# A change to a kernel

A Trainium2 kernel in Tile for eight cores. Each change is traced through the code before it is run; then its result is given, and at the end why.

## The inputs

From the reference program:

~~~python
D_MODEL = 1024
BATCH = 1
SEQ = 256
DEPTH = 2
D_MIX = D_MODEL
N_ATTN_HEADS = 8
HEAD_DIM = 64
D_ATTN = N_ATTN_HEADS * HEAD_DIM
D_LRU = D_MIX - D_ATTN
N_LRU_BLOCKS = 8
LRU_BLOCK = D_LRU // N_LRU_BLOCKS
CONV_WIDTH = 4
LRU_C = 8.0
DILATED_PATTERNS = ((128, 1), (512, 4), (2048, 16))
N_BUCKETS = 32
MAX_DISTANCE = 2048
D_IN = 3 * D_ATTN + 2 * D_LRU
D_FF_DENSE = 2816
N_EXPERTS = 8
TOP_K = 2
D_FF_EXPERT = 3584
N_DENSE = (DEPTH + 1) // 2
N_MOE = DEPTH // 2
DEEPNORM_ALPHA = (2.0 * DEPTH) ** 0.25
DEEPNORM_BETA = (8.0 * DEPTH) ** -0.25
LN_EPS = 1e-5
RMS_EPS = 1e-6
NEG_INF = -1e30
kernel_name = 'hybrid_rglru_dilated_attn_moe'
f32 = jnp.float32
_drawn_inputs = setup_float32
def setup_float32(seed: int = 0) -> dict:
    key = jax.random.key(0)
    ks = jax.random.split(key, 24)
    nrm = lambda k, shape, scale: jax.random.normal(k, shape, f32) * scale
    a0 = jax.random.uniform(ks[9], (DEPTH, D_LRU), f32, minval=0.9, maxval=0.999)
    s0 = a0 ** (1.0 / LRU_C)
    return {
        'x': nrm(ks[0], (BATCH, SEQ, D_MODEL), 1.0),
        'w_in': nrm(ks[1], (DEPTH, D_MODEL, D_IN), D_MODEL ** -0.5),
        'conv_w': nrm(ks[2], (DEPTH, CONV_WIDTH, 1, D_LRU), CONV_WIDTH ** -0.5),
        'conv_b': nrm(ks[3], (DEPTH, D_LRU), 0.01),
        'w_a': nrm(ks[4], (DEPTH, N_LRU_BLOCKS, LRU_BLOCK, LRU_BLOCK), LRU_BLOCK ** -0.5),
        'b_a': nrm(ks[5], (DEPTH, D_LRU), 0.01),
        'w_x': nrm(ks[6], (DEPTH, N_LRU_BLOCKS, LRU_BLOCK, LRU_BLOCK), LRU_BLOCK ** -0.5),
        'b_x': nrm(ks[7], (DEPTH, D_LRU), 0.01),
        'lru_lambda': jnp.log(s0) - jnp.log1p(-s0),
        'rel_bias': nrm(ks[8], (N_BUCKETS, N_ATTN_HEADS), 0.5),
        'g_attn': 1.0 + nrm(ks[10], (DEPTH, D_ATTN), 0.02),
        'g_lru': 1.0 + nrm(ks[11], (DEPTH, D_LRU), 0.02),
        'w_out': nrm(ks[12], (DEPTH, D_MIX, D_MODEL), D_MIX ** -0.5 * DEEPNORM_BETA),
        'ln1_g': 1.0 + nrm(ks[13], (DEPTH, D_MODEL), 0.02),
        'ln1_b': nrm(ks[14], (DEPTH, D_MODEL), 0.01),
        'ln2_g': 1.0 + nrm(ks[15], (DEPTH, D_MODEL), 0.02),
        'ln2_b': nrm(ks[16], (DEPTH, D_MODEL), 0.01),
        'ffn_w_gate': nrm(ks[17], (N_DENSE, D_MODEL, D_FF_DENSE), D_MODEL ** -0.5),
        'ffn_w_up': nrm(ks[18], (N_DENSE, D_MODEL, D_FF_DENSE), D_MODEL ** -0.5),
        'ffn_w_down': nrm(ks[19], (N_DENSE, D_FF_DENSE, D_MODEL), D_FF_DENSE ** -0.5 * DEEPNORM_BETA),
        'router_w': nrm(ks[20], (N_MOE, D_MODEL, N_EXPERTS), D_MODEL ** -0.5),
        'moe_w_gate': nrm(ks[21], (N_MOE, N_EXPERTS, D_MODEL, D_FF_EXPERT), D_MODEL ** -0.5),
        'moe_w_up': nrm(ks[22], (N_MOE, N_EXPERTS, D_MODEL, D_FF_EXPERT), D_MODEL ** -0.5),
        'moe_w_down': nrm(ks[23], (N_MOE, N_EXPERTS, D_FF_EXPERT, D_MODEL), D_FF_EXPERT ** -0.5 * DEEPNORM_BETA),
    }
def setup_float32(seed=0):
    import zlib
    import numpy as np
    out = dict(_drawn_inputs(seed))
    spreads = {}
    factors = {'b_a': 22.949, 'b_x': 8.0, 'g_attn': 6.386, 'g_lru': 11.953}
    for name, (base, spread) in spreads.items():
        noise = np.random.default_rng([zlib.crc32(name.encode()), seed]).standard_normal(out[name].shape)
        drawn = base * np.exp(spread * noise) if base else spread * noise
        out[name] = __import__('jax').numpy.asarray(drawn.astype(out[name].dtype))
    for name, factor in factors.items():
        out[name] = (out[name] * factor).astype(out[name].dtype)
    return out
def setup_inputs():
    return {k: jnp.asarray(v).astype(jnp.bfloat16) for k, v in setup_float32(0).items()}
~~~

## The kernel

This version passes the check below. Parts that the changes do not touch are left out, as marked.

~~~python
import numpy as np
import ml_dtypes
import concourse.bass as bass
from concourse import mybir
BF = mybir.dt.bfloat16
F32 = mybir.dt.float32
AF = mybir.ActivationFunctionType
OP = mybir.AluOpType
AX = mybir.AxisListType
M8 = ("core_a", "core_b", "hbm")
G = [list(range(8))]
ALPHA = 4.0 ** 0.25
# ... lines 13 to 38 left out
def _consts():
# ... lines 40 to 47 left out
    lc = np.where(ok, np.log(np.maximum(c, 1)), -1e30).astype(np.float32)[None]
    bf = ml_dtypes.bfloat16
    big = np.zeros((128, 1024), np.float32)
# ... lines 51 to 57 left out
    big[0:16:2, 900:901] = 1
    return dict(big=big.astype(bf), lc=lc, anti=np.eye(128, dtype=np.float32)[::-1].copy(), sel=_sel().astype(bf))
# ... lines 60 to 62 left out
    s[1::2, 128:] = 1 / 512
    return s
def kernel(tc, ins, outs):
# ... lines 66 to 76 stand in the diff
            tc.tile_pool(name="dr", bufs=1, space=bass.MemoryType.DRAM) as dp:
        def bank(i, dt=F32):
            n = 512 if dt == F32 else 1024
            return pp.tile([128, n], dt, name=f"bk{i}", tag=f"b{i}")
        def tl(shape, dt, tag, bufs=1):
            return kp.tile(shape, dt, name=tag, tag=tag, bufs=bufs)
        def slot():
            return sp.tile([128, 11264], BF, name="slot", tag="slot")
        def big():
            return tl([128, 5120], BF, "big", 2)
        def coll(pairs):
            with tc.collective(replica_groups=G, shared_outs=[o for o, _, _ in pairs], sems=1) as cc:
                inc = 0
                for o, i, kw in pairs:
                    inc += cc.remote_dma_broadcast_einops(o, i, remote_sem=cc.sems[0], **kw)
# ... lines 92 to 137 stand in the diff
        V.tensor_tensor(out=rr[:], in0=b6[0:1, 0:384], in1=lc[:], op=OP.add)
        rrd = dp.tile([1, 384], F32, name="rrd")
        S.dma_start(out=rrd[:], in_=rr[:])
# ... lines 141 to 149 stand in the diff
        pieces = []
        def add_piece(dst, src_):
            pieces.append((dst, src_))
        for wt, nm in ((fg, "ffn_w_gate"), (fu, "ffn_w_up")):
            s_ = ins[nm][0].rearrange("(k p) f -> p k f", p=128)
            for k in (0, 4):
                add_piece(wt[:, k:k + 4], s_[:, k:k + 4])
        add_piece(fd[:, 0:2, :], ins["ffn_w_down"][0, 0:256].rearrange("(k p) d -> p k d", p=128))
        add_piece(fd[0:96, 2, :], ins["ffn_w_down"][0, 256:352])
        wsl = {}
        def expert_pieces(e):
            t = slot()
            gu_ = t[:, 0:7168].rearrange("p (k f) -> p k f", k=8)
            dn = t[:, 7168:11264].rearrange("p (k d) -> p k d", k=4)
            wsl[e] = (gu_, dn)
            for m, nm in ((0, "moe_w_gate"), (448, "moe_w_up")):
                s_ = ins[nm][0, e].rearrange("(k p) f -> p k f", p=128)
                for k in (0, 4):
                    add_piece(gu_[:, k:k + 4, m:m + 448], s_[:, k:k + 4])
            s_ = ins["moe_w_down"][0, e]
# ... lines 170 to 175 stand in the diff
                d_ = SY.dma_start(out=dst, in_=s_)
                if dep is not None:
                    tc.add_manual_dep(d_.ins, dep.ins.name, mybir.DependencyInfo(mybir.DependencyClass.Sync, mybir.DependencyReason.DATA))
        eps6 = kp.tile([128, 1], F32, name="eps6")
        V.memset(eps6[:], 1e-6)
        pb = bank(7, BF)
        T.transpose(pb[:, 0:96], prm[:, :], ident[0:96, 0:96])
# ... lines 183 to 199 stand in the diff
        T.matmul(b6[:, 0:256], lhsT=anti[:], rhs=tp[:], start=True, stop=True)
        toep = kp.tile([128, 256], F32, name="toep")
        V.tensor_copy(toep[:], b6[:, 0:256])
        xT0 = tl([128, 8, 256], BF, "xa", 2)
        for a in range(2):
            for h in range(2):
                b = bank(a * 2 + h, BF)
                for k in range(4):
                    T.transpose(b[:, k * 128:(k + 1) * 128], x_tok[:, a, (h * 4 + k) * 128:(h * 4 + k + 1) * 128], ident)
# ... lines 209 to 215 stand in the diff
            b = bank(7)
            for k in range(8):
                T.matmul(b[:, 0:64], lhsT=meanc, rhs=zs[:, k].rearrange("p a t -> p (a t)"), start=(k == 0), stop=(k == 7))
            st = tl([128, 4, 32], F32, "st")
            S.activation(st[:, 2], b[:, 0:32], AF.Square)
            V.scalar_tensor_tensor(out=st[:, 2], in0=b[:, 32:64], scalar=1e-5, in1=st[:, 2], op0=OP.add, op1=OP.subtract)
            S.activation(st[:, 3], st[:, 2], AF.Sqrt)
            o = 32 + 32 * which + 8 * l
            gg = pr[:, o:o + 8].unsqueeze(2).to_broadcast([128, 8, 32])
            bb = pr[:, o + 16:o + 24].unsqueeze(2).to_broadcast([128, 8, 32])
            V.tensor_tensor(out=z[:], in0=z[:], in1=b[:, 0:32].unsqueeze(1).to_broadcast([128, 8, 32]), op=OP.subtract)
            V.reciprocal(st[:, 1], st[:, 3])
            zg = tl([128, 8, 32], F32, "zg")
            V.tensor_tensor(out=zg[:], in0=z[:], in1=gg, op=OP.mult)
            V.tensor_tensor(out=zg[:], in0=zg[:], in1=st[:, 1:2].to_broadcast([128, 8, 32]), op=OP.mult)
            xb = tl([128, 8, 32], BF, "xb", 2)
            V.tensor_tensor(out=xb[:], in0=zg[:], in1=bb, op=OP.add)
            xn = tl([128, 8, 32], F32, "xn", 2)
            P.tensor_tensor(out=xn[:], in0=zg[:], in1=bb, op=OP.add)
            return xn, xb
        def gather_x(xb):
            xa = tl([128, 8, 8, 32], BF, "xa", 2)
            coll([(xa[:], xb[:], dict(repeat="R p k t -> S p k R t"))])
# ... lines 239 to 281 stand in the diff
            V.tensor_tensor(out=sm[:, 128:384], in0=sc[:, 128:384], in1=toep[:, :], op=OP.add)
            V.tensor_reduce(out=mx[:, 0:1], in_=sm[:, 0:128], axis=AX.X, op=OP.max, negate=True)
# ... lines 284 to 324 stand in the diff
            ssq = tl([2, 256], BF, "ssq")
            S.copy(ssq[:], b[0:2, 0:256])
            ya = tl([128, 8, 256], BF, "ya")
            sa = tl([16, 32], BF, "sa")
            coll([(ya[:], y[:], dict(repeat="R p f -> S p R f"))])
            coll([(sa[:], ssq[:].rearrange("p (s t) -> p s t", s=8), dict(rearrange="R p S f -> S (R p) f"))])
            ab = bank(0)
            bb2 = bank(1)
            first = None
            for r_ in range(8):
                mm = T.matmul(ab[:, 0:256], lhsT=wo[l][0:64, r_, :], rhs=ya[0:64, r_, :], start=(r_ == 0), stop=(r_ == 7))
                first = first or mm
# ... lines 337 to 341 left out
            ma = tl([128, 8, 2, 32], BF, "ma")
            coll([(ma[:], mt[:], dict(rearrange="R p S h t -> S p R h t"))])
            sb = bank(2)
            for h in range(2):
                T.matmul(sb[:, h * 32:(h + 1) * 32], lhsT=sel[:, h * 128:(h + 1) * 128], rhs=sa[:], start=True, stop=True)
            rs = tl([128, 2, 32], F32, "rs")
            S.activation(rs[:], sb[:, 0:64].rearrange("p (a t) -> p a t", a=2), AF.Sqrt, bias=eps6[:])
            V.reciprocal(rs[:], rs[:])
            xs = tl([128, 8, 32], F32, "xs")
            S.mul(xs[:], xown[:], ALPHA)
            z = tl([128, 8, 32], F32, "z")
# ... lines 353 to 366 stand in the diff
        xa = gather_x(xb)
# ... lines 368 to 391 stand in the diff
        S.mul(xs[:], xn[:], ALPHA)
        b = bank(0)
        first = None
        for r_ in range(8):
            mm = T.matmul(b[:, 0:256], lhsT=ident, rhs=yr[:, r_, :], start=(r_ == 0), stop=(r_ == 7))
            first = first or mm
        expert_pieces(4)
        issue(3, first)
        z = tl([128, 8, 32], F32, "z")
        V.scalar_tensor_tensor(out=z[:].rearrange("p k t -> p (k t)"), in0=b[:, 0:256], scalar=0.5, in1=xs[:].rearrange("p k t -> p (k t)"), op0=OP.mult, op1=OP.add)
        xn, xb = layernorm(0, 1, z)
        S.activation(warm[0:64, 0:1], xb[0:64, 0, 0:1], AF.Exp, scale=0.0)
        xa = gather_x(xb)
        rhs1 = lambda k, xa=xa: xa[:, k]
# ... lines 406 to 418 stand in the diff
        for k in range(8):
            T.matmul(lb[0:32, 0:8], lhsT=xn[:, k, :], rhs=rwf[:, k, :], start=(k == 0), stop=(k == 7))
        lg = kp.tile([32, 8], F32, name="lg")
# ... lines 422 to 447 stand in the diff
        pos = b[:, 0:16].rearrange("p (a e) -> p a e", a=2)
        first = T.matmul(pos, lhsT=tri, rhs=rt[:, :, 0:8], start=True, stop=False, skip_group_check=True)
        T.matmul(pos[:, 1], lhsT=ones, rhs=rt[:, 0, 0:8], start=False, stop=False, skip_group_check=True)
        for a in range(2):
            T.matmul(pos, lhsT=ones, rhs=rt[:, a, 8:16].unsqueeze(1).to_broadcast([128, 2, 8]), start=False, stop=(a == 1), skip_group_check=True)
        expert_pieces(5)
        issue(40, first)
        b2 = bank(2)
        for a in range(2):
            T.matmul(b2[0:1, 0:16], lhsT=ones[:, 0:1], rhs=rt[:, a, 0:16], start=(a == 0), stop=(a == 1))
        ps1 = kp.tile([128, 2, 8], F32, name="ps1")
        V.scalar_tensor_tensor(out=ps1[:], in0=pos, scalar=1.0, in1=rt[:, :, 0:8], op0=OP.add, op1=OP.mult)
        p8 = kp.tile([128, 2, 8], F32, name="p8")
        for a in range(2):
            V.max(p8[:, a], ps1[:, a])
        pmt = tl([128, 2, 2, 512], BF, "ya")
        pm, pt_ = pmt[:, 0], pmt[:, 1]
# ... lines 465 to 473 stand in the diff
                b = bank(pbk[c % 2][hh])
                for k in range(4):
# ... lines 476 to 499 stand in the diff
            par[0] += 1
            g, u = bank(2 * o), bank(2 * o + 1)
            for i in range(7):
                dst = g[:, i * 128:(i + 1) * 128] if i < 4 else u[:, (i - 4) * 128:(i - 3) * 128]
# ... lines 504 to 510 stand in the diff
            S.activation(sg[0:64, 3], g[0:64, 3], AF.Silu)
            V.tensor_tensor(out=he[0:64, 0], in0=sg[0:64, 0], in1=g[64:128, 3], op=OP.mult)
            V.tensor_tensor(out=he[64:128, 0:3], in0=sg[64:128, 0:3], in1=u[0:64, 0:3], op=OP.mult)
            V.tensor_tensor(out=he[0:64, 1:4], in0=sg[0:64, 1:4], in1=u[64:128, 0:3], op=OP.mult)
            return he, o
        def down(e, win, he, o):
            gu_, dn = wsl[e]
            for hh in range(2):
                b = bank(4 + 2 * o + hh)
# ... lines 520 to 533 stand in the diff
        for e in range(8):
            win = slice(0, 128) if e == 0 else bass.ds(val(8 + e), 128)
            cur = (e, win) + up(e, win)
# ... lines 537 to 548 stand in the diff
                cw_ = kp.tile([128, 4], F32, name="cw_")
                wcm = tl([128, 2, 1024], BF, "av")
                wm = wcm[:, 0].rearrange("p (a j) -> p a j", a=2)
                cm = wcm[:, 1].rearrange("p (j t) -> p j t", j=4)
# ... lines 553 to 559 stand in the diff
                    P.tensor_tensor(out=wm[:, a], in0=wm[:, a], in1=pt_[:, a], op=OP.add)
                for a in range(2):
                    b = bank(4 + 2 * (par[0] % 2) + a, BF)
                    for j in range(4):
# ... lines 564 to 570 stand in the diff
        b = bank(0)
        ys = tl([128, 4, 128], BF, "uc")
        for j in range(4):
            for r_ in range(8):
                T.matmul(b[:, j * 128:(j + 1) * 128], lhsT=yr[:, r_, j * 128:(j + 1) * 128], rhs=ident, start=(r_ == 0), stop=(r_ == 7))
        V.tensor_copy(ys[:], b[:, 0:512].rearrange("p (j d) -> p j d", j=4))
        b = bank(1)
        for j in range(4):
            T.matmul(b[:, 0:256], lhsT=ys[:, j], rhs=cm[:, j], start=(j == 0), stop=(j == 3))
        ft = kp.tile([128, 8, 2, 16], BF, name="ft")
        V.tensor_copy(ft[:].rearrange("p s a t -> p a s t"), b[:, 0:256].rearrange("p (a s t) -> p a s t", a=2, s=8))
        fa = kp.tile([128, 8, 32], BF, name="fa")
        coll([(fa[:], ft[:].rearrange("p s a t -> p s (a t)"), dict(rearrange="R p S f -> S p R f"))])
        z = tl([128, 8, 32], F32, "z")
# ... lines 585 to 595 stand in the diff
~~~

## The check

Each version is built for the chip and then run in the instruction-level simulator with its race detector on. The run must end, and the outputs must be finite and agree with the reference within bounds. A version can fail by a data race, a semaphore race, a deadlock, NaN or inf, wrong values, a read of memory that it has not written, or a refusal by the build. The simulator fills memory that was never written with NaN and refuses most reads of bytes that still belong to an earlier tile. Tile gives a tile its slot at its first write; tiles of one tag take their slots in the order in which the code first writes them, while other ready work may be reordered; a deadlock over slots is found when the kernel is built.

## Change 1, to the kernel above

~~~diff
--- before.py
+++ after.py
@@ -66,11 +66,11 @@
     nc = tc.nc
     V, S, P, T, SY = nc.vector, nc.scalar, nc.gpsimd, nc.tensor, nc.sync
     out = outs[0]
-    pid = nc.partition_id()
     cst = _consts()
     cd = {k: nc.inline_tensor(v, name="c_" + k) for k, v in cst.items()}
     dram = lambda t: t if isinstance(t, bass.AP) else t.ap()
     L = slice(64, 128)
+    H = slice(0, 64)
     with tc.sbuf_pool(name="keep", bufs=1) as kp, \
             tc.tile_pool(name="slots", bufs=6) as sp, \
             tc.psum_pool(name="ps", bufs=1) as pp, \
@@ -92,46 +92,58 @@
                 cc.wait_inc(cc.sems[0], inc, acquire=[o for o, _, _ in pairs])
         x_tok = tl([128, 2, 1024], BF, "xtok")
         SY.dma_start(out=x_tok[:], in_=ins["x"][0].rearrange("(a p) d -> p a d", p=128))
-        cb_ = kp.tile([128, 1024], BF, name="cb_")
-        S.dma_start(out=cb_[:], in_=dram(cd["big"]))
-        ident, meanc, ones, tri = (cb_[:, i * 128:(i + 1) * 128] for i in range(4))
-        ohc, ind = cb_[0:32, 512:896], cb_[:, 896:898]
-        rb = kp.tile([32, 1], BF, name="rb")
-        S.dma_start(out=rb[:], in_=ins["rel_bias"][:, :])
-        lc = tl([1, 384], F32, "gl")
-        S.dma_start(out=lc[:], in_=dram(cd["lc"]))
+        pid = nc.partition_id()
+        idt = kp.tile([128, 128], BF, name="idt")
+        ident = idt[:]
+        S.dma_start(out=ident, in_=dram(cd["big"])[:, 0:128])
+        wz = kp.tile([128, 512], BF, name="wz")
+        V.memset(wz[:], 0.0)
+        def warmup(n, b=7, cols=512):
+            t = bank(b)
+            for _ in range(n):
+                T.matmul(t[:, 0:cols], lhsT=wz[:, 0:128], rhs=wz[:, 0:cols], start=True, stop=True)
+        warmup(9)
+        wt0 = big()
         sa_ = slot()
         sb_ = slot()
-        wi = [sb_[:, l * 2560:(l + 1) * 2560].rearrange("p (k b c) -> p k b c", k=8, b=5) for l in range(2)]
+        wi = [t[:, 0:2560].rearrange("p (k b c) -> p k b c", k=8, b=5) for t in (wt0, sb_)]
         wo = [sb_[:, 5120 + l * 1024:6144 + l * 1024].rearrange("p (r d) -> p r d", r=8) for l in range(2)]
         def load_wi(l):
             s_ = ins["w_in"][l].rearrange("(k p) (b c) -> p k b c", p=128, c=512)
-            for n, pos in ((0, 0), (3, 1), (1, 2), (4, 3), (2, 4)):
-                SY.dma_start(out=wi[l][:, :, pos, :], in_=s_[:, :, n, bass.ds(pid * 64, 64)])
+            for k in range(0, 8, 4):
+                SY.dma_start(out=wi[l][:, k:k + 4], in_=s_[:, k:k + 4, :, bass.ds(pid * 64, 64)])
         def load_wo(l):
             s_ = ins["w_out"][l].rearrange("(h r c) d -> h c r d", h=2, r=8)
             SY.dma_start(out=wo[l][0:64], in_=s_[0])
             SY.dma_start(out=wo[l][64:128], in_=s_[1])
         load_wi(0)
+        rb = kp.tile([32, 1], BF, name="rb")
+        P.dma_start(out=rb[:], in_=ins["rel_bias"][:, :])
         prm = kp.tile([96, 128], BF, name="prm")
-        P.memset(prm[:], 0.0)
-        P.dma_start(out=prm[0:8, 64:128], in_=ins["conv_w"].rearrange("l k o c -> (l k o) c"))
+        V.memset(prm[:], 0.0)
+        P.dma_start(out=prm[0:8, 0:64], in_=ins["conv_w"].rearrange("l k o c -> (l k o) c"))
         for j, k in enumerate(("conv_b", "b_a", "b_x", "lru_lambda")):
-            P.dma_start(out=prm[8 + 2 * j:10 + 2 * j, 64:128], in_=ins[k][:, :])
+            P.dma_start(out=prm[8 + 2 * j:10 + 2 * j, 0:64], in_=ins[k][:, :])
+        lc = tl([1, 384], F32, "gl")
+        S.dma_start(out=lc[:], in_=dram(cd["lc"]))
+        cb_ = kp.tile([128, 896], BF, name="cb_")
+        S.dma_start(out=cb_[:], in_=dram(cd["big"])[:, 128:1024])
+        meanc, ones, tri = (cb_[:, i * 128:(i + 1) * 128] for i in range(3))
+        ohc, ind = cb_[0:32, 384:768], cb_[:, 768:770]
+        anti = kp.tile([128, 128], F32, name="anti")
+        S.dma_start(out=anti[:], in_=dram(cd["anti"]))
         P.dma_start(out=prm[16:18, 0:64], in_=ins["g_attn"][:, bass.ds(pid * 64, 64)])
         P.dma_start(out=prm[16:18, 64:128], in_=ins["g_lru"][:, bass.ds(pid * 64, 64)])
         wax = []
         for l in range(2):
-            w = kp.tile([128, 2, 64], BF, name=f"wax{l}")
-            S.dma_start(out=w[64:128, 0, :], in_=ins["w_a"][l, 0])
-            S.dma_start(out=w[64:128, 1, :], in_=ins["w_x"][l, 0])
+            w = kp.tile([64, 2, 64], BF, name=f"wax{l}")
+            P.dma_start(out=w[:, 0, :], in_=ins["w_a"][l, 0])
+            P.dma_start(out=w[:, 1, :], in_=ins["w_x"][l, 0])
             wax.append(w)
         for j, k in enumerate(("ln1_g", "ln1_b", "ln2_g", "ln2_b")):
             P.dma_start(out=prm[32 + 16 * j:48 + 16 * j, :], in_=ins[k].rearrange("l (r c) -> (l r) c", c=128))
         sel = kp.tile([16, 256], BF, name="sel")
-        S.dma_start(out=sel[:], in_=dram(cd["sel"]))
-        anti = kp.tile([128, 128], F32, name="anti")
-        S.dma_start(out=anti[:], in_=dram(cd["anti"]))
+        P.dma_start(out=sel[:], in_=dram(cd["sel"]))
         b6 = bank(6)
         T.matmul(b6[0:1, 0:384], lhsT=rb[:], rhs=ohc, start=True, stop=True)
         rr = tl([1, 384], F32, "av")
@@ -141,9 +153,8 @@
         tp = tl([128, 256], F32, "uc")
         ra = rrd[:]
         S.dma_start(out=tp[:], in_=bass.AP(ra.tensor, ra.offset, [[1, 128], [1, 256]]))
-        load_wo(0)
         rw = kp.tile([128, 8, 8], BF, name="rw")
-        S.dma_start(out=rw[:], in_=ins["router_w"][0].rearrange("(k p) e -> p k e", p=128))
+        P.dma_start(out=rw[:], in_=ins["router_w"][0].rearrange("(k p) e -> p k e", p=128))
         fg = sa_[:, 0:2816].rearrange("p (k f) -> p k f", k=8)
         fu = sa_[:, 2816:5632].rearrange("p (k f) -> p k f", k=8)
         fd = sa_[:, 5632:8704].rearrange("p (k d) -> p k d", k=3)
@@ -170,6 +181,7 @@
             add_piece(dn[:, 0:2], s_[0:256].rearrange("(k p) d -> p k d", p=128))
             add_piece(dn[:, 2], s_[256:384])
             add_piece(dn[0:64, 3], s_[384:448])
+            P.memset(dn[64:128, 3], 0.0)
         def issue(n, dep=None):
             for _ in range(min(n, len(pieces))):
                 dst, s_ = pieces.pop(0)
@@ -183,17 +195,17 @@
         pr = kp.tile([128, 96], F32, name="pr")
         V.tensor_copy(pr[:], pb[:, 0:96])
         lru = kp.tile([128, 8, 2], F32, name="lru")
-        lam = pr[L, 14:16]
-        V.tensor_scalar(out=lru[L, 3], in0=lam, scalar1=-1.0, scalar2=None, op0=OP.mult)
-        V.tensor_tensor(out=lru[L, 4], in0=lru[L, 3], in1=lam, op=OP.min)
-        S.activation(lru[L, 5], lru[L, 4], AF.Exp)
-        S.activation(lru[L, 6], lru[L, 5], AF.Ln, bias=1.0)
+        lam = pr[H, 14:16]
+        V.tensor_scalar(out=lru[H, 3], in0=lam, scalar1=-1.0, scalar2=None, op0=OP.mult)
+        V.tensor_tensor(out=lru[H, 4], in0=lru[H, 3], in1=lam, op=OP.min)
+        S.activation(lru[H, 5], lru[H, 4], AF.Exp)
+        S.activation(lru[H, 6], lru[H, 5], AF.Ln, bias=1.0)
         warm = kp.tile([128, 2], F32, name="warm")
-        S.activation(warm[L, :], lru[L, 6], AF.Exp)
-        V.scalar_tensor_tensor(out=lru[L, 7], in0=lru[L, 3], scalar=0.0, in1=lru[L, 6], op0=OP.max, op1=OP.add)
-        V.tensor_scalar(out=lru[L, 0], in0=lru[L, 7], scalar1=-4.0, scalar2=None, op0=OP.mult)
-        V.tensor_scalar(out=lru[L, 1], in0=pr[L, 10:12], scalar1=0.5, scalar2=None, op0=OP.mult)
-        V.tensor_scalar(out=lru[L, 2], in0=pr[L, 12:14], scalar1=0.5, scalar2=None, op0=OP.mult)
+        S.activation(warm[H, :], lru[H, 6], AF.Exp)
+        V.scalar_tensor_tensor(out=lru[H, 7], in0=lru[H, 3], scalar=0.0, in1=lru[H, 6], op0=OP.max, op1=OP.add)
+        V.tensor_scalar(out=lru[H, 0], in0=lru[H, 7], scalar1=-4.0, scalar2=None, op0=OP.mult)
+        V.tensor_scalar(out=lru[H, 1], in0=pr[H, 10:12], scalar1=0.5, scalar2=None, op0=OP.mult)
+        V.tensor_scalar(out=lru[H, 2], in0=pr[H, 12:14], scalar1=0.5, scalar2=None, op0=OP.mult)
         gl2 = kp.tile([128, 2], F32, name="gl2")
         V.tensor_scalar(out=gl2[L, :], in0=pr[L, 16:18], scalar1=0.5, scalar2=None, op0=OP.mult)
         b6 = bank(6)
@@ -209,7 +221,7 @@
                 (V.tensor_copy if h else S.copy)(xT0[:, h * 4:(h + 1) * 4, a * 128:(a + 1) * 128], b[:, 0:512].rearrange("p (k t) -> p k t", k=4))
         xo = tl([128, 8, 32], F32, "xn", 2)
         V.tensor_copy(xo[:], xT0[:, :, bass.ds(pid * 32, 32)])
-        def layernorm(l, which, z, dep=None):
+        def layernorm(l, which, z):
             zs = tl([128, 8, 2, 32], BF, "zs")
             S.copy(zs[:, :, 0, :], z[:])
             V.tensor_tensor(out=zs[:, :, 1, :], in0=z[:], in1=z[:], op=OP.mult)
@@ -239,43 +251,45 @@
             return xa
         def mixer(l, rhs, tok, xown, nstream):
             w = wi[l]
-            qu, kg, vv = bank(0), bank(1), bank(2)
+            ug, qk, vv = bank(0), bank(1), bank(2)
             first = None
-            for (bk, blk) in ((qu, 0), (kg, 1)):
+            for (bk, blk) in ((ug, 3), (qk, 0)):
                 for k in range(8):
-                    lw = w[:, k, 2 * blk:2 * blk + 2, :].rearrange("p b c -> p (b c)")
+                    lw = w[:, k, blk:blk + 2, :].rearrange("p b c -> p (b c)")
                     mm = T.matmul(bk[:, 0:256], lhsT=lw, rhs=rhs(k), start=(k == 0), stop=(k == 7))
                     first = first or mm
             issue(nstream[0], first)
             for a in range(2):
                 for k in range(8):
-                    T.matmul(vv[:, a * 64:(a + 1) * 64], lhsT=tok(k, a), rhs=w[:, k, 4, :], start=(k == 0), stop=(k == 7))
+                    T.matmul(vv[:, a * 64:(a + 1) * 64], lhsT=tok(k, a), rhs=w[:, k, 2, :], start=(k == 0), stop=(k == 7))
+            uc = tl([64, 256], F32, "uc")
+            ub = tl([64, 256], BF, "ub")
+            cw = lambda j: pr[H, 4 * l + j:4 * l + j + 1]
+            S.activation(uc[:], ug[H, 0:256], AF.Identity, bias=pr[H, 8 + l:9 + l], scale=cw(3))
+            for s in (1, 2):
+                V.scalar_tensor_tensor(out=uc[:, s:256], in0=ug[H, 0:256 - s], scalar=cw(3 - s), in1=uc[:, s:256], op0=OP.mult, op1=OP.add)
+            S.copy(ub[:, 0:3], uc[:, 0:3])
+            V.scalar_tensor_tensor(out=ub[:, 3:256], in0=ug[H, 0:253], scalar=cw(0), in1=uc[:, 3:256], op0=OP.mult, op1=OP.add)
+            ri = bank(4)
+            T.matmul(ri[H, 0:256], lhsT=wax[l][:, 0, :], rhs=ub[:], start=True, stop=True)
+            T.matmul(ri[H, 256:512], lhsT=wax[l][:, 1, :], rhs=ub[:], start=True, stop=True)
+            gl = tl([128, 3, 256], F32, "gl")
+            gp = ug[L, 0:256]
+            S.activation(gl[L, 0], gp, AF.Square)
             q = tl([64, 256], BF, "q")
             kk = tl([64, 256], BF, "k")
             v = tl([128, 2, 64], BF, "v")
-            uc = tl([128, 256], F32, "uc")
-            cw = lambda j: pr[L, 4 * l + j:4 * l + j + 1]
-            S.activation(uc[L, :], qu[L, 0:256], AF.Identity, bias=pr[L, 8 + l:9 + l], scale=cw(3))
-            S.activation(q[:], qu[0:64, 0:256], AF.Copy, scale=0.125)
-            for s in (1, 2, 3):
-                V.scalar_tensor_tensor(out=uc[L, s:256], in0=qu[L, 0:256 - s], scalar=cw(3 - s), in1=uc[L, s:256], op0=OP.mult, op1=OP.add)
-            S.copy(kk[:], kg[0:64, 0:256])
-            ub = tl([128, 256], BF, "ub")
-            S.copy(ub[L, :], uc[L, :])
-            V.tensor_copy(v[:], vv[:, 0:128].rearrange("p (a c) -> p a c", a=2))
+            S.activation(q[:], qk[H, 0:256], AF.Copy, scale=0.125)
+            V.tensor_copy(kk[:], qk[L, 0:256])
             sc = bank(3)
             T.matmul(sc[:, 0:128], lhsT=q[:, 0:128], rhs=kk[:, 0:128], start=True, stop=True)
             T.matmul(sc[:, 128:384], lhsT=q[:, 128:256], rhs=kk[:, :], start=True, stop=True)
-            ri = bank(4)
-            T.matmul(ri[L, 0:256], lhsT=wax[l][L, 0, :], rhs=ub[L, :], start=True, stop=True)
-            T.matmul(ri[L, 256:512], lhsT=wax[l][L, 1, :], rhs=ub[L, :], start=True, stop=True)
-            th = tl([128, 2, 256], F32, "th")
+            th = tl([64, 2, 256], F32, "th")
             av = tl([128, 4, 256], F32, "av")
-            S.activation(th[L, 0], ri[L, 0:256], AF.Tanh, bias=lru[L, 1, l:l + 1], scale=0.5)
-            c0 = lru[L, 0, l:l + 1]
-            S.activation(av[L, 0], th[L, 0], AF.Exp, bias=c0, scale=c0)
-            S.activation(av[L, 1], th[L, 0], AF.Tanh, bias=c0, scale=c0)
-            S.activation(th[L, 1], ri[L, 256:512], AF.Tanh, bias=lru[L, 2, l:l + 1], scale=0.5)
+            S.activation(th[:, 0], ri[H, 0:256], AF.Tanh, bias=lru[H, 1, l:l + 1], scale=0.5)
+            c0 = lru[H, 0, l:l + 1]
+            S.activation(av[H, 0], th[:, 0], AF.Exp, bias=c0, scale=c0)
+            S.activation(av[H, 1], th[:, 0], AF.Tanh, bias=c0, scale=c0)
             sm = tl([128, 384], F32, "sm")
             mx = tl([128, 2], F32, "mx")
             V.tensor_tensor(out=sm[:, 0:128], in0=sc[:, 0:128], in1=toep[:, 128:256], op=OP.add)
@@ -284,41 +298,41 @@
             V.tensor_reduce(out=mx[:, 1:2], in_=sm[:, 128:384], axis=AX.X, op=OP.max, negate=True)
             pe = tl([128, 384], BF, "pe")
             ls = tl([128, 2], F32, "ls")
-            S.activation(pe[:, 0:128], sm[:, 0:128], AF.Exp, bias=mx[:, 0:1], accum_out=ls[:, 0:1])
-            S.activation(pe[:, 128:384], sm[:, 128:384], AF.Exp, bias=mx[:, 1:2], accum_out=ls[:, 1:2])
-            gl = tl([128, 3, 256], F32, "gl")
-            gp = kg[L, 0:256]
-            S.activation(gl[L, 0], gp, AF.Square)
+            S.activation(th[:, 1], ri[H, 256:512], AF.Tanh, bias=lru[H, 2, l:l + 1], scale=0.5)
+            P.tensor_tensor(out=av[H, 2], in0=av[H, 0], in1=av[H, 0], op=OP.mult)
             P.tensor_scalar(out=gl[L, 0], in0=gl[L, 0], scalar1=0.044715, scalar2=1.0, op0=OP.mult, op1=OP.add)
             V.tensor_tensor(out=gl[L, 0], in0=gl[L, 0], in1=gp, op=OP.mult)
             S.activation(gl[L, 1], gl[L, 0], AF.Tanh, scale=0.7978845608028654)
-            V.scalar_tensor_tensor(out=gl[L, 2], in0=gl[L, 1], scalar=1.0, in1=gp, op0=OP.add, op1=OP.mult)
+            S.activation(pe[:, 0:128], sm[:, 0:128], AF.Exp, bias=mx[:, 0:1], accum_out=ls[:, 0:1])
+            last = S.activation(pe[:, 128:384], sm[:, 128:384], AF.Exp, bias=mx[:, 1:2], accum_out=ls[:, 1:2])
+            S.activation(warm[0:64, 0:1], ls[0:64, 1:2], AF.Sqrt, scale=0.0)
+            V.scalar_tensor_tensor(out=av[H, 2], in0=av[H, 2], scalar=1.0, in1=av[H, 1], op0=OP.add, op1=OP.mult)
+            V.tensor_scalar(out=av[H, 2], in0=av[H, 2], scalar1=0.0, scalar2=-0.25, op0=OP.min, op1=OP.mult)
+            V.scalar_tensor_tensor(out=av[H, 1], in0=th[:, 1], scalar=1.0, in1=ub[:], op0=OP.add, op1=OP.mult)
+            S.activation(av[H, 2], av[H, 2], AF.Sqrt)
             rl = tl([128, 2], F32, "rl")
             V.reciprocal(rl[:], ls[:])
-            V.tensor_scalar(out=pe[:, 0:128], in0=pe[:, 0:128], scalar1=rl[:, 0:1], scalar2=None, op0=OP.mult)
-            V.tensor_scalar(out=pe[:, 128:384], in0=pe[:, 128:384], scalar1=rl[:, 1:2], scalar2=None, op0=OP.mult)
-            pt = bank(5, BF)
+            V.tensor_copy(v[:], vv[:, 0:128].rearrange("p (a c) -> p a c", a=2))
+            dg = tl([128, 2, 128], BF, "dg")
+            for a in range(2):
+                V.tensor_scalar(out=dg[:, a], in0=ident, scalar1=rl[:, a:a + 1], scalar2=None, op0=OP.mult)
+            pt = bank(5)
             for j in range(3):
-                T.transpose(pt[:, j * 128:(j + 1) * 128], pe[:, j * 128:(j + 1) * 128], ident)
+                T.matmul(pt[:, j * 128:(j + 1) * 128], lhsT=pe[:, j * 128:(j + 1) * 128], rhs=dg[:, min(j, 1)], start=True, stop=True)
             pts = tl([128, 384], BF, "pts")
-            V.tensor_copy(pts[:], pt[:, 0:384])
+            V.scalar_tensor_tensor(out=gl[L, 2], in0=gl[L, 1], scalar=1.0, in1=gp, op0=OP.add, op1=OP.mult)
+            S.copy(pts[:], pt[:, 0:384])
             ob = bank(6)
             T.matmul(ob[0:64, 0:256], lhsT=v[:, 0, :], rhs=pts[:, 0:256], start=True, stop=False, skip_group_check=True)
             T.matmul(ob[0:64, 128:256], lhsT=v[:, 1, :], rhs=pts[:, 256:384], start=False, stop=True, skip_group_check=True)
-            V.tensor_tensor(out=av[L, 2], in0=av[L, 0], in1=av[L, 0], op=OP.mult)
-            V.scalar_tensor_tensor(out=av[L, 2], in0=av[L, 2], scalar=1.0, in1=av[L, 1], op0=OP.add, op1=OP.mult)
-            V.tensor_scalar(out=av[L, 2], in0=av[L, 2], scalar1=0.0, scalar2=-0.25, op0=OP.min, op1=OP.mult)
-            S.activation(warm[0:64, 0:1], pe[0:64, 0:1], AF.Copy)
-            S.activation(av[L, 2], av[L, 2], AF.Sqrt)
-            V.scalar_tensor_tensor(out=av[L, 1], in0=th[L, 1], scalar=1.0, in1=uc[L, :], op0=OP.add, op1=OP.mult)
-            V.tensor_tensor(out=av[L, 1], in0=av[L, 1], in1=av[L, 2], op=OP.mult)
-            V.tensor_tensor_scan(av[L, 3], av[L, 0], av[L, 1], 0.0, OP.mult, OP.add)
-            V.tensor_tensor(out=gl[L, 0], in0=gl[L, 2], in1=av[L, 3], op=OP.mult)
             y = tl([128, 256], BF, "y")
             sq = tl([128, 256], BF, "sq")
-            V.tensor_scalar(out=y[0:64, :], in0=ob[0:64, 0:256], scalar1=pr[0:64, 16 + l:17 + l], scalar2=None, op0=OP.mult)
-            V.tensor_scalar(out=y[L, :], in0=gl[L, 0], scalar1=gl2[L, l:l + 1], scalar2=None, op0=OP.mult)
-            S.activation(sq[0:64], ob[0:64, 0:256], AF.Square)
+            V.tensor_tensor(out=av[H, 1], in0=av[H, 1], in1=av[H, 2], op=OP.mult)
+            V.tensor_tensor_scan(av[L, 3], av[H, 0], av[H, 1], 0.0, OP.mult, OP.add)
+            S.activation(y[H, :], ob[0:64, 0:256], AF.Copy, scale=pr[0:64, 16 + l:17 + l])
+            S.activation(sq[H], ob[0:64, 0:256], AF.Square)
+            V.scalar_tensor_tensor(out=y[L, :], in0=gl[L, 2], scalar=gl2[L, l:l + 1], in1=av[L, 3], op0=OP.mult, op1=OP.mult)
+            V.tensor_tensor(out=gl[L, 0], in0=gl[L, 2], in1=av[L, 3], op=OP.mult)
             S.activation(sq[L], gl[L, 0], AF.Square, scale=0.5)
             b = bank(7)
             T.matmul(b[0:2, 0:256], lhsT=ind, rhs=sq[:], start=True, stop=True)
@@ -353,14 +367,15 @@
             z2 = tl([128, 8, 32], F32, "uc")
             fz = V.tensor_tensor(out=z[:], in0=ma[:, :, 0], in1=rs[:, 0:1].to_broadcast([128, 8, 32]), op=OP.mult)
             issue(nstream[2], fz)
+            V.tensor_tensor(out=z2[:], in0=ma[:, :, 1], in1=rs[:, 1:2].to_broadcast([128, 8, 32]), op=OP.mult)
             V.tensor_tensor(out=z[:], in0=z[:], in1=xs[:], op=OP.add)
-            P.tensor_tensor(out=z2[:], in0=ma[:, :, 1], in1=rs[:, 1:2].to_broadcast([128, 8, 32]), op=OP.mult)
             V.tensor_tensor(out=z[:], in0=z[:], in1=z2[:], op=OP.add)
             return layernorm(l, 0, z)
         for e in range(4):
             expert_pieces(e)
         rhs0 = lambda k: xT0[:, k, :]
         tok0 = lambda k, a: xT0[:, k, a * 128:(a + 1) * 128]
+        load_wo(0)
         xn, xb = mixer(0, rhs0, tok0, xo, (6, 1, 2))
         load_wi(1)
         load_wo(1)
@@ -368,24 +383,28 @@
         h = tl([128, 3, 256], BF, "sm")
         FT = [(0, 128), (128, 128), (256, 96)]
         first = None
+        fb = [bank(i) for i in range(3)]
+        th = tl([128, 3, 256], F32, "gl")
+        for m, wt in enumerate((fg, fu)):
+            for i, (f0, fn) in enumerate(FT):
+                for k in range(8):
+                    mm = T.matmul(fb[i][0:fn, m * 256:(m + 1) * 256], lhsT=wt[:, k, f0:f0 + fn], rhs=xa[:, k], start=(k == 0), stop=(k == 7))
+                    first = first or mm
+                if m == 0:
+                    S.activation(th[0:fn, i], fb[i][0:fn, 0:256], AF.Tanh, scale=0.5)
+                    V.scalar_tensor_tensor(out=th[0:fn, i], in0=th[0:fn, i], scalar=1.0, in1=fb[i][0:fn, 0:256], op0=OP.add, op1=OP.mult)
+                else:
+                    V.tensor_tensor(out=h[0:fn, i], in0=th[0:fn, i], in1=fb[i][0:fn, 256:512], op=OP.mult)
+        issue(4, first)
+        S.activation(warm[0:64, 0:1], th[0:64, 2, 0:1], AF.Sqrt, scale=0.0)
+        yT = big()[:, 0:2048].rearrange("p (s d t) -> p s d t", s=8, d=8)
+        yb = [bank(3 + d) for d in range(4)]
         for i, (f0, fn) in enumerate(FT):
-            b = bank(i)
-            for m, wt in enumerate((fg, fu)):
-                for k in range(8):
-                    mm = T.matmul(b[0:fn, m * 256:(m + 1) * 256], lhsT=wt[:, k, f0:f0 + fn], rhs=xa[:, k], start=(k == 0), stop=(k == 7))
-                    first = first or mm
-            th = tl([128, 2, 256], F32, "th")
-            S.activation(th[0:fn, 0], b[0:fn, 0:256], AF.Tanh, scale=0.5)
-            V.scalar_tensor_tensor(out=th[0:fn, 1], in0=th[0:fn, 0], scalar=1.0, in1=b[0:fn, 0:256], op0=OP.add, op1=OP.mult)
-            V.tensor_tensor(out=h[0:fn, i], in0=th[0:fn, 1], in1=b[0:fn, 256:512], op=OP.mult)
-        issue(4, first)
-        S.activation(warm[0:64, 0:1], th[0:64, 0, 0:1], AF.Sqrt, scale=0.0)
-        yT = big()[:, 0:2048].rearrange("p (s d t) -> p s d t", s=8, d=8)
-        for d in range(8):
-            b = bank(3 + d % 4)
-            for i, (f0, fn) in enumerate(FT):
-                T.matmul(b[:, 0:256], lhsT=fd[0:fn, i, d * 128:(d + 1) * 128], rhs=h[0:fn, i], start=(i == 0), stop=(i == 2))
-            (V.tensor_copy if d % 2 else S.copy)(yT[:, :, d, :], b[:, 0:256].rearrange("p (s t) -> p s t", s=8))
+            for d in range(8):
+                T.matmul(yb[d // 2][:, (d % 2) * 256:(d % 2 + 1) * 256], lhsT=fd[0:fn, i, d * 128:(d + 1) * 128], rhs=h[0:fn, i],
+                         start=(i == 0 and d % 2 == 0), stop=(i == 2), skip_group_check=True)
+        for d in range(4):
+            (V.tensor_copy if d % 2 else S.copy)(yT[:, :, 2 * d:2 * d + 2, :].rearrange("p s d t -> p d s t"), yb[d][:, 0:512].rearrange("p (d s t) -> p d s t", d=2, s=8))
         yr = big()[:, 0:2048].rearrange("p (r f) -> p r f", r=8)
         coll([(yr, yT.rearrange("p s d t -> p s (d t)"), dict(rearrange="R p S f -> S p R f"))])
         xs = tl([128, 8, 32], F32, "xs")
@@ -406,13 +425,13 @@
         tok1 = lambda k, a, xa=xa: xa[:, k, a * 4:(a + 1) * 4].rearrange("p r t -> p (r t)")
         xn, xb = mixer(1, rhs1, tok1, xn, (8, 1, 2))
         otok = tl([32, 1024], BF, "otok")
-        b = bank(1, BF)
-        for k in range(8):
-            T.transpose(b[0:32, k * 128:(k + 1) * 128], xb[:, k, :], ident)
-        V.tensor_copy(otok[:, 0:512], b[0:32, 0:512])
-        S.copy(otok[:, 512:1024], b[0:32, 512:1024])
-        xg = tl([128, 2, 1024], BF, "xtok")
-        coll([(xg[:], otok[:].rearrange("(a t) d -> a t d", a=2) if False else otok[:], dict(repeat="R (a t) d -> S (R t) a d", sizes=dict(a=2)))])
+        def to_tokens(dst, xb):
+            bs = [bank(0, BF), bank(1, BF)]
+            for k in range(8):
+                T.transpose(bs[k // 4][0:32, (k % 4) * 128:(k % 4 + 1) * 128], xb[:, k, :], ident)
+            V.tensor_copy(dst[:, 0:512], bs[0][0:32, 0:512])
+            S.copy(dst[:, 512:1024], bs[1][0:32, 0:512])
+        to_tokens(otok, xb)
         rwf = kp.tile([128, 8, 8], F32, name="rwf")
         P.tensor_copy(rwf[:], rw[:])
         lb = bank(2)
@@ -422,26 +441,31 @@
         V.tensor_copy(lg[:], lb[0:32, 0:8])
         t8 = kp.tile([32, 8], F32, name="t8")
         ex = kp.tile([32, 8], F32, name="ex")
-        rt1 = kp.tile([32, 24], BF, name="rt1")
+        rt1 = kp.tile([32, 16], BF, name="rt1")
         den = kp.tile([32, 2], F32, name="den")
-        zz = kp.tile([128, 16], F32, name="zz")
+        zz = kp.tile([32, 8], F32, name="zz")
         V.memset(zz[:], 0.0)
         V.max(t8[:], lg[:])
-        V.tensor_scalar(out=den[:, 1:2], in0=t8[:, 0:1], scalar1=-1.0, scalar2=None, op0=OP.mult)
-        S.activation(ex[:], lg[:], AF.Exp, bias=den[:, 1:2])
         sl = kp.tile([32, 8], F32, name="sl")
         V.tensor_scalar(out=sl[:], in0=lg[:], scalar1=t8[:, 1:2], scalar2=None, op0=OP.is_ge)
         V.tensor_copy(rt1[:, 0:8], sl[:])
         cs = kp.tile([32, 8], F32, name="cs")
-        V.tensor_tensor_scan(cs[:], sl[:], zz[0:32, 0:8], 0.0, OP.add, OP.add)
+        V.tensor_tensor_scan(cs[:], sl[:], zz[:], 0.0, OP.add, OP.add)
         V.tensor_tensor(out=rt1[:, 8:16], in0=cs[:], in1=sl[:], op=OP.subtract)
+        xg = tl([128, 2, 1024], BF, "xtok")
+        rt = kp.tile([128, 2, 16], BF, name="rt")
+        tok_pat = dict(repeat="R (a t) d -> S (R t) a d", sizes=dict(a=2))
+        coll([(rt[:], rt1[:], tok_pat), (xg[:], otok[:], tok_pat)])
+        V.tensor_scalar(out=den[:, 1:2], in0=t8[:, 0:1], scalar1=-1.0, scalar2=None, op0=OP.mult)
+        S.activation(ex[:], lg[:], AF.Exp, bias=den[:, 1:2])
         V.tensor_tensor(out=ex[:], in0=ex[:], in1=sl[:], op=OP.mult)
         V.tensor_reduce(out=den[:, 0:1], in_=ex[:], axis=AX.X, op=OP.add)
         V.reciprocal(den[:, 0:1], den[:, 0:1])
-        V.tensor_scalar(out=rt1[:, 16:24], in0=ex[:], scalar1=den[:, 0:1], scalar2=None, op0=OP.mult)
+        cm1 = kp.tile([32, 8], BF, name="cm1")
+        V.tensor_scalar(out=cm1[:], in0=ex[:], scalar1=den[:, 0:1], scalar2=None, op0=OP.mult)
         S.activation(warm[0:32, 0:1], ex[:, 0:1], AF.Silu, scale=0.0)
-        rt = kp.tile([128, 2, 24], BF, name="rt")
-        coll([(rt[:], rt1[:], dict(repeat="R (a t) d -> S (R t) a d", sizes=dict(a=2)))])
+        rc = kp.tile([128, 2, 8], BF, name="rc")
+        coll([(rc[:], cm1[:], tok_pat)])
         iota = tl([128, 512], F32, "th")
         P.iota(iota[:], pattern=[[1, 512]], base=1, channel_multiplier=0, allow_small_or_imprecise_dtypes=True)
         b = bank(3)
@@ -465,9 +489,9 @@
         xsel = big()[:].rearrange("p (k j) -> p k j", k=8)
         P.memset(xsel[:, :, 512:640], 0.0)
         pbk = [(4, 5), (6, 7)]
-        def onehot(c0, c1):
+        def onehot(c0, c1, engines):
             for a in range(2):
-                V.tensor_scalar(out=pt_[:, a, c0:c1], in0=iota[:, c0:c1], scalar1=p8[:, a, 0:1], scalar2=None, op0=OP.is_equal)
+                engines[a].tensor_scalar(out=pt_[:, a, c0:c1], in0=iota[:, c0:c1], scalar1=p8[:, a, 0:1], scalar2=None, op0=OP.is_equal)
                 V.scalar_tensor_tensor(out=pm[:, a, c0:c1], in0=iota[:, c0:c1], scalar=p8[:, a, 1:2], in1=pt_[:, a, c0:c1], op0=OP.is_equal, op1=OP.add)
         def gather(c):
             for hh in range(2):
@@ -476,24 +500,27 @@
                     for a in range(2):
                         T.matmul(b[:, k * 128:(k + 1) * 128], lhsT=xg[:, a, (hh * 4 + k) * 128:(hh * 4 + k + 1) * 128], rhs=pm[:, a, c * 128:(c + 1) * 128], start=(a == 0), stop=(a == 1))
                 (V.tensor_copy if hh else S.copy)(xsel[:, hh * 4:hh * 4 + 4, c * 128:(c + 1) * 128], b[:, 0:512].rearrange("p (k j) -> p k j", k=4))
-        onehot(0, 128)
+        onehot(0, 128, (V, V))
         gather(0)
         cf = kp.tile([1, 32], F32, name="cf")
         ci = kp.tile([1, 32], mybir.dt.int32, name="ci")
         V.tensor_copy(cf[:, 0:16], b2[0:1, 0:16])
         V.scalar_tensor_tensor(out=cf[:, 16:24], in0=cf[:, 0:8], scalar=-128.0, in1=cf[:, 8:16], op0=OP.add, op1=OP.add)
         V.tensor_scalar(out=cf[:, 16:24], in0=cf[:, 16:24], scalar1=0.0, scalar2=None, op0=OP.max)
-        V.tensor_reduce(out=cf[:, 24:25], in_=cf[:, 0:2], axis=AX.X, op=OP.max)
-        V.tensor_reduce(out=cf[:, 25:26], in_=cf[:, 2:8], axis=AX.X, op=OP.max)
-        V.tensor_copy(ci[:, 0:26], cf[:, 0:26])
-        onehot(128, 512)
+        V.tensor_reduce(out=cf[:, 24:25], in_=cf[:, 0:8], axis=AX.X, op=OP.max)
+        V.tensor_copy(ci[:, 0:25], cf[:, 0:25])
+        onehot(128, 512, (P, P))
         for c in range(1, 4):
             gather(c)
         yT = big()[:].rearrange("p (k j) -> p k j", k=8)
-        PE_, AC_, DV_ = mybir.EngineType.PE, mybir.EngineType.Activation, mybir.EngineType.DVE
-        def val(i, mx=512):
-            return nc.values_load(ci[0:1, i:i + 1], engines=[PE_, AC_, DV_], min_val=0, max_val=mx)
+        ENG = [mybir.EngineType.PE, mybir.EngineType.Activation, mybir.EngineType.DVE]
+        ENGD = ENG + [mybir.EngineType.SP, mybir.EngineType.Pool]
+        def val(i, mx=512, engines=ENG):
+            return nc.values_load(ci[0:1, i:i + 1], engines=engines, min_val=0, max_val=mx)
         par = [0]
+        hes = [kp.tile([128, 4, 128], BF, name=f"he{i}") for i in range(2)]
+        for t in hes:
+            P.memset(t[64:128, 3], 0.0)
         def up(e, win):
             gu_, dn = wsl[e]
             o = par[0] % 2
@@ -504,7 +531,7 @@
                 for k in range(8):
                     T.matmul(dst, lhsT=gu_[:, k, i * 128:(i + 1) * 128], rhs=xsel[:, k, win], start=(k == 0), stop=(k == 7))
             sg = tl([128, 4, 128], F32, "xa", 2)
-            he = tl([128, 4, 128], BF, "he", 2)
+            he = hes[o]
             g = g[:].rearrange("p (i n) -> p i n", i=4)
             u = u[:].rearrange("p (i n) -> p i n", i=4)
             S.activation(sg[:, 0:3], g[:, 0:3], AF.Silu)
@@ -520,14 +547,16 @@
                 for k in range(4):
                     d = hh * 4 + k
                     for i in range(4):
-                        n = 64 if i == 3 else 128
-                        T.matmul(b[:, k * 128:(k + 1) * 128], lhsT=dn[0:n, i, d * 128:(d + 1) * 128], rhs=he[0:n, i], start=(i == 0), stop=(i == 3))
+                        T.matmul(b[:, k * 128:(k + 1) * 128], lhsT=dn[:, i, d * 128:(d + 1) * 128], rhs=he[:, i], start=(i == 0), stop=(i == 3))
                 (V.tensor_copy if hh else S.copy)(yT[:, hh * 4:hh * 4 + 4, win], b[:, 0:512].rearrange("p (k j) -> p k j", k=4))
-        def overflow(es, flag):
+        def overflow(flag):
             with tc.If(flag > 128, preferred_fallthrough_block=False):
-                for e in es:
-                    n = val(e)
+                for e in (2, 3, 4, 5, 6, 7, 0, 1):
+                    n = val(e, engines=ENGD)
                     with tc.If(n > 128, preferred_fallthrough_block=False):
+                        if e < 2:
+                            expert_pieces(e)
+                            issue(40)
                         win = bass.ds(val(16 + e, 384), 128)
                         down(e, win, *up(e, win))
         prev = None
@@ -537,12 +566,8 @@
             if prev is not None:
                 down(*prev)
             prev = cur
-            if e == 1:
-                down(*prev)
-                prev = None
-                overflow((0, 1), val(24))
-                for n in (6, 7):
-                    expert_pieces(n)
+            if e in (1, 2):
+                expert_pieces(5 + e)
                 issue(40)
             if e == 2:
                 eq = kp.tile([128, 4, 8], F32, name="eq")
@@ -553,7 +578,7 @@
                 for a in range(2):
                     for s in range(2):
                         i = a * 2 + s
-                        V.scalar_tensor_tensor(out=eq[:, i], in0=ps1[:, a], scalar=p8[:, a, s:s + 1], in1=rt[:, a, 16:24], op0=OP.is_equal, op1=OP.mult)
+                        V.scalar_tensor_tensor(out=eq[:, i], in0=ps1[:, a], scalar=p8[:, a, s:s + 1], in1=rc[:, a], op0=OP.is_equal, op1=OP.mult)
                         V.tensor_reduce(out=cw_[:, i:i + 1], in_=eq[:, i], axis=AX.X, op=OP.add)
                     V.tensor_scalar(out=pt_[:, a], in0=iota[:], scalar1=p8[:, a, 0:1], scalar2=cw_[:, 2 * a:2 * a + 1], op0=OP.is_equal, op1=OP.mult)
                     V.tensor_scalar(out=wm[:, a], in0=iota[:], scalar1=p8[:, a, 1:2], scalar2=cw_[:, 2 * a + 1:2 * a + 2], op0=OP.is_equal, op1=OP.mult)
@@ -564,7 +589,7 @@
                         T.transpose(b[:, j * 128:(j + 1) * 128], wm[:, a, j * 128:(j + 1) * 128], ident)
                     V.tensor_copy(cm[:, :, a * 128:(a + 1) * 128], b[:, 0:512].rearrange("p (j t) -> p j t", j=4))
         down(*prev)
-        overflow((2, 3, 4, 5, 6, 7), val(25))
+        overflow(val(24, engines=ENGD))
         S.activation(warm[0:64, 0:1], yT[0:64, 0, 0:1], AF.Sqrt, scale=0.0)
         yr = big()[:, 0:4096].rearrange("p (r j) -> p r j", r=8)
         coll([(yr, yT[:, :, 0:512], dict(rearrange="R p S f -> S p R f"))])
@@ -585,11 +610,7 @@
         V.scalar_tensor_tensor(out=z[:], in0=xn[:], scalar=ALPHA, in1=fa[:], op0=OP.mult, op1=OP.add)
         xn, xb = layernorm(1, 1, z)
         ot = tl([32, 1024], BF, "otok")
-        b = bank(1, BF)
-        for k in range(8):
-            T.transpose(b[0:32, k * 128:(k + 1) * 128], xb[:, k, :], ident)
-        V.tensor_copy(ot[:, 0:512], b[0:32, 0:512])
-        S.copy(ot[:, 512:1024], b[0:32, 512:1024])
+        to_tokens(ot, xb)
         oa = slot()[0:32, 0:8192].rearrange("p (r d) -> p r d", r=8)
         coll([(oa, ot[:], dict(repeat="R p f -> S p R f"))])
         SY.dma_start(out=out[0].rearrange("(r p) d -> p r d", r=8), in_=oa)
~~~

### Trace

1. The diff, in order.
- Setup: `pid` moves below the `x_tok` load; `H = slice(0, 64)` is added. Identity becomes `idt`, and `cb_` loses its first 128 columns. `wz` and `warmup(9)` are added on bank 7.
- `wi[0]` moves to `wt0` (tag big); `load_wi` becomes two DMAs over five blocks. LRU parameters move to partitions 0:64. Several loads move queue.
- `expert_pieces` gains a Pool memset of `dn[64:128, 3]`. `lru` moves to H.
- Mixer: banks become `ug`, `qk`, `vv`; normalisation goes through `dg`; the scan output crosses to L.
- FFN: gate tiles first, then up; the down product packs two groups per bank in banks 3 to 6.
- Routing: `rt` has 16 columns and shares a collective with `xg`; weights travel as `rc`.
- Experts: `hes` is persistent, contraction is full 128, and one `overflow` runs at the end and reloads experts 0 and 1. `to_tokens` uses banks 0 and 1.

2. Constants. Old columns: meanc 128:256, ones 256:384, tri 384:512, ohc 512:896, ind 896:898. Minus 128 they become 0, 128, 256, 384:768 and 768:770, which is what the new slices read. `ident` comes from columns 0:128. Whether a left-out line reads the mark at column 900 cannot be seen.

3. Warm-up. `V.memset(wz[:], 0.0)` precedes nine matmuls with start set, 512 fp32 columns, exactly one bank. `pb = bank(7, BF)` takes the tag afterwards. Nothing reads the zeros.

4. Projection blocks. `w_in` has 2560 columns, so b = 5 in the order q, k, v, u, gate. Each DMA has destination and source shape [128, 4, 5, 64]; k = 0 and 4 cover all eight. `(ug, 3)` takes u to rows 0:64 and gate to 64:128; `(qk, 0)` takes q and k; v is index 2. All consumers agree: uc reads `ug[H]`, gp reads `ug[L]`, kk reads `qk[L]`. The Trainium skill does not say how many dimensions such a DMA may have beyond the partition; the shape is plain.

5. Parameters. `prm[0:8, 0:64]` and rows 8:16 columns 0:64 transpose into `pr[0:64, 0:16]`. `g_lru` stays at columns 64:128, hence `pr[L, 16:18]`, still read by `gl2`. The memset covers all of prm before the DMAs.

6. Convolution. At s = 1 taps cw(2), at s = 2 cw(1), then `ub[:, 3:256]` adds cw(0) times `ug[H, 0:253]`. Columns 0:3 are copied from uc. All 256 columns of ub are written. Using ub later instead of uc costs one bf16 rounding.

7. LRU. Pool squares a into `av[H, 2]`, all SBUF. Then (a²+1)·tanh(log a) is clamped, times -0.25, square-rooted: half the root of 1-a². Does `av[H, 1]` get overwritten early? asks about an earlier read: its old value is read by an earlier vector instruction, and Tile tracks that overlap. The scan reads av[H,0] and av[H,1], both from partition 0, so no two SBUF inputs start in different quadrants. Output is at 64. The following products take `gl[L, 2]` and `av[L, 3]`, both starting at 64, so the Vector-engine hang described by the Trainium skill (VectorE: DVE Perf Modes) is not set up. `y[L]` is gl2 times both, the old value.

8. Attention. pt for j is pe_jᵀ·diag(rl). j = 0 uses dg[0]; j = 1 and 2 use dg[1], matching tokens 128:256. Three starts in bank 5 clear bits but not completed data. pts has 384 columns from fp32. No vector instruction here has two PSUM inputs: `gl*gp` has one. The `Copy` with pointer scale into `y[H]` takes a [64,1] SBUF operand on matching partitions.

9. FFN. Bank i gets gate in 0:256, complete at k = 7, then up with a new start in 256:512. The Trainium skill (PSUM) says a start clears bits over the bank, not data, so gate survives. Reads of gate beside later writes in that bank are ordered by Tile. For i = 2, fn = 96, and every read stops at 96.

10. Down packing. Is d = 1 at i = 0 safe without start? d = 0 starts in `yb[0]` and clears the whole bank's bits; d = 1 finds 256:512 clear and overwrites. i = 1 and 2 then add to both halves. d = 7 works the same in `yb[3]`, after d = 6. No later start hits those banks before evacuation. The copy maps (d s t) = 2·8·32 = 512 onto the same order in yT.

11. Slots, six. First writes now are the memsets of experts 0 to 3, then `load_wo(0)` into sb_, then sa_ through `issue`: six tiles. Expert 4 needs one free: sa_ is done after the FFN. Expert 5 takes sb_ after mixer 1. Slots come from a free pool, so experts 0 to 3 need not leave first. At e = 1, `down` of 0 precedes `expert_pieces(6)`; at e = 2, `down` of 1 precedes expert 7. All six hold 2 to 7.

12. Overflow asks for experts 0 and 1 last. The loop runs 2 to 7 first, so those tiles' last users precede the reload. The reload uses Pool and SP, and `ENGD` gives both the flag. `pieces` is empty before, so `issue(40)` moves exactly the seven new ones, and `wsl[e]` is replaced before `up`. Results: the overflow window ends at the expert's own last column, so running it after later experts overwrites no neighbour. ci index 24 is the maximum over all eight.

13. Big tag, two slots: wt0, yT, yr, xsel, yT, yr. The third reuses wt0, whose last reader is mixer 0; the sixth takes xsel, last read in overflow. Both precede in code.

14. Full contraction. `he[64:128, 3]` is zeroed once per buffer and `up` writes only 64:128 of 0:3 and 0:64 of 0:4. `dn[64:128, 3]` is zeroed per slot and DMA fills 0:64. No NaN enters. up(2) reuses hes[0] after down(0).

15. Collectives. rt and xg share one semaphore, but `wait_inc` waits for the summed count, so partial arrival cannot pass. [32,16] and [32,8] split into a = 2, t = 16, giving 128 rows. `rc[:, a]` replaces columns 16:24.

16. Space. Slots 135168, big 20480 and xtok 4096 give 159744. The other tags (gl 3072, av 4096, xa 8192, ya 4096, th 2048, otok 2048, xn 2048, sm 1536, dg 512 and the rest, taking the left-out mt as 1024) bring 201376. Keep tiles (wz 1024, cb_ 1792, hes 2048, toep 1024, ft and fa 1024, the rest) add 10848. The total is 212224 against about 212,800: it fits by about 600 bytes, with mt not printed.

17. Weighing. No step produced a certain fault. The residual risks are the narrow space margin, the slot reuse inside conditionals and the four-dimensional DMA. The riskiest new access is the packed down product, closed by `start=(i == 0 and d % 2 == 0)`; next is the expert reload, closed by the order `(2, 3, 4, 5, 6, 7, 0, 1)`. The forecast is a pass.

Verdict before the run: it passes the check (chance of passing: 77 in 100).

### Result

The version deadlocked.

~~~text
concourse.bass_interp.DeadlockException: Deadlock detected!
Tile slot_2707 (needed by I-2706, BassTileConditionalBlock from kernel.py::556) is waiting for a slot of tag 'slot' (without tag= or offset=, a tile's tag is its name) of pool 'slots' (bufs=6); all of that tag's slots are held by slot_1160, slot_1281, slot_226, slot_228, slot_551, slot_850.
If the tiles on a line above must be live at the same time, raise bufs= for their tag or give some of them another tag.
Core 0, ins I-2842, BassTileConditionalBlock from kernel.py::556 deadlocked waiting for instruction I-2827, InstTensorCopy from kernel.py::551 to complete in instruction I-2842
Core 0, ins I-2842, BassTileConditionalBlock from kernel.py::556 deadlocked waiting for instruction I-2809, InstTensorCopy from kernel.py::551 to complete in instruction I-2842
Core 0, ins I-2842, BassTileConditionalBlock from kernel.py::556 deadlocked waiting for instruction I-2708, InstMemset from kernel.py::184 to start in instruction I-2842
Core 0, ins I-2842, BassTileConditionalBlock from kernel.py::556 deadlocked waiting for instruction I-2787, InstActivation from kernel.py::537 to start in instruction I-2842
Core 0 deadlocked waiting for tile slot slot_2707 (space=SB, bytes=2883584, tag=Some("slot_slots_98")) in instruction I-2706
~~~

## Trying a fix

The message says tile slot_2707, needed inside conditional block I-2706 of line 556 (`with tc.If(n > 128...)`), finds all six `slots` buffers held. After `expert_pieces(5 + e)` at e = 1 and 2, six expert tiles are live: 2 to 7, very likely the six names listed. The change put `expert_pieces(e)`, hence `slot()`, inside `overflow`. The loop's order does not help: experts 2 to 7 are also read in arms of the same outer `tc.If(flag > 128...)`, scheduled as one unit, and their tiles were taken outside it, so their release must follow it. The memset I-2708, line 184, therefore never starts. The reload needs storage already held. The tiles of experts 2 and 3 are dead once their own arms are past; a seventh slot of 22528 bytes would not fit.

~~~diff
--- before.py
+++ after.py
@@ -169,6 +169,8 @@
         add_piece(fd[0:96, 2, :], ins["ffn_w_down"][0, 256:352])
         wsl = {}
-        def expert_pieces(e):
-            t = slot()
+        held = {}
+        def expert_pieces(e, over=None):
+            t = slot() if over is None else held[over]
+            held[e] = t
             gu_ = t[:, 0:7168].rearrange("p (k f) -> p k f", k=8)
             dn = t[:, 7168:11264].rearrange("p (k d) -> p k d", k=4)
@@ -556,5 +558,5 @@
                     with tc.If(n > 128, preferred_fallthrough_block=False):
                         if e < 2:
-                            expert_pieces(e)
+                            expert_pieces(e, over=e + 2)
                             issue(40)
                         win = bass.ds(val(16 + e, 384), 128)
~~~

No tile of tag `slot` is then first written inside the conditional: experts 0 and 1 are reloaded over tiles 2 and 3, after the arms that read those. The memset and the seven DMAs refill every byte the products read, and nothing later reads weights 2 and 3. Space is unchanged. `oa` takes its slot after the join. The risk is a second fault that the build never reached: DMAs inside nested arms, or a race elsewhere in this large change. A pass is likelier. Chance of passing: 77 in 100.

The patched version was refused by the build.

~~~text
ValueError: Unable to balance aps with more than 3 dims for APs big_128 and w_in with shapes [128, 20, 1, 64] and [128, 4, 5, 64]; aps [[5120, 128], [64, 20], [1, 1], [1, 64]] and [[2560, 128], [327680, 4], [512, 5], [1, 64]]
Generated at kernel.py:114
ant_traceback:   File "test.py", line 546, in test_kernel
_ret = kernel(tc, ins, outs)
File "kernel.py", line 119, in kernel
load_wi(0)
File "kernel.py", line 114, in load_wi
SY.dma_start(out=wi[l][:, k:k + 4], in_=s_[:, k:k + 4, :, bass.ds(pid * 64, 64)])
I-131:  SP DMACopy out=[sym_ap(big_128), R64[SP_bcreg0_lo:SP_bcreg0_hi]] in=[sym_ap(w_in), R64[SP_bcreg0_lo:SP_bcreg0_hi]] queue=qSPDynamicHW mode=Copy oob_is_err=True cce_op=AluOpType.bypass single_packet=False ant_dge_precooked=False  update:S[DMAHW4_88]+=16 layer=timed_kernel
~~~

### A second try, on top of the first

The slot deadlock is gone from the output, and another fault of the same change shows, which the first one hid. The message names line 114, reached from `load_wi(0)` at line 119. Its source keeps four dimensions, [2560, 128], [327680, 4], [512, 5], [1, 64]: between blocks 64 of 512 columns are taken, so k, b and c cannot merge. The destination merges k and b, since 4 * 5 = 20 rows of 64 lie 64 apart, but matching the source needs all four, and the build balances three. The change set this off by moving k and all blocks at once; `load_wi(1)` runs the same line. One block per DMA leaves [128, 8, 64] on both sides, the form the passing kernel used. The new block order 0 to 4 stays, with u and gate first.

~~~diff
--- before.py
+++ after.py
@@ -111,6 +111,6 @@
         def load_wi(l):
             s_ = ins["w_in"][l].rearrange("(k p) (b c) -> p k b c", p=128, c=512)
-            for k in range(0, 8, 4):
-                SY.dma_start(out=wi[l][:, k:k + 4], in_=s_[:, k:k + 4, :, bass.ds(pid * 64, 64)])
+            for n in (3, 4, 0, 1, 2):
+                SY.dma_start(out=wi[l][:, :, n, :], in_=s_[:, :, n, bass.ds(pid * 64, 64)])
         def load_wo(l):
             s_ = ins["w_out"][l].rearrange("(h r c) d -> h c r d", h=2, r=8)
~~~

Each of the five DMAs has three dimensions, and together they write all 8 * 5 * 64 = 2560 columns of each `wi[l]`, every block at its own index, as the mixer reads them. No tile or byte is added. Both calls of `load_wi` are mended by the one line. The other printed loads have at most three dimensions. What remains is a race or wrong value that no run has reached, above all in the conditional reload. Chance of passing: 77 in 100.

The patched version passed the check.

The run confirms that the kernel builds and agrees with the reference; it was not run on a chip. No run shows that the arms of the reload hunk were taken. The patches cure both faults for the check, giving up the two-DMA form of `load_wi`; one DMA per k would also do. "so k, b and c cannot merge" gives the reason for b and c alone: k and b stay apart because 327680 is not 5 * 512.

## Why change 1 failed

The rule that decides the deadlock comes from Tile's description: a tile is released only after all its accessors, and an `If` is scheduled as a discrete unit, so a tile taken before the block and used in it frees nothing there. Before the change, no `slot()` call stood inside an `If`: the tiles of experts 6 and 7 were requested after the first `overflow` had closed.

The second fault has its own rule, printed by the build: access patterns with more than three dimensions cannot be balanced, the partition included, once mergeable ones are merged. The earlier `load_wi` fixed the block in each DMA, which left partition, k and column.

On a chip. The build stops while the instructions are being ordered, so no program exists and nothing reaches a chip.

The trace in hindsight. Step 12 went wrong. It says "The loop runs 2 to 7 first, so those tiles' last users precede the reload." That is program order, and it was taken for release. It was never asked whether a tile can be released while the enclosing `If` is still being scheduled.

Step 11 already had the decisive count, "All six hold 2 to 7". Joined with `down(e, win, *up(e, win))`, which uses all six tiles in the same block, it shows the cycle before a run. Step 17 then closed the reload with `(2, 3, 4, 5, 6, 7, 0, 1)`. That order frees nothing inside the block, though it is what lets the patched version overwrite the tiles of experts 2 and 3.

Step 4 stopped at equal shapes, [128, 4, 5, 64] on both sides, and called the shape plain. The strides of the source had to be written out: 2560, 327680, 512 and 1, of which no two neighbours merge. Step 17 listed the four-dimensional DMA as a risk and left it uncounted.

To carry over. When a change moves a tile request into a Tile `If`, count the tag's slots at that point and check that one can be free there: never taken, or released by accessors lying wholly before the outermost block; a slot held by a tile that was both first written and last used earlier inside that block may serve too, but do not count on it. A tile that was first written before the block and is still used inside it does not free its slot there, however early in the block its last accessor stands. When a change merges DMAs, write out the strides of both sides and count the dimensions that cannot merge.
